# A change to a kernel

A Trainium2 kernel in raw Bass. Each change is traced through the code before it is run; then its result is given, and at the end why.

## The inputs

From the reference program:

~~~python
D_MODEL = 1024
BATCH = 1
SEQ = 512
DEPTH = 1
CHUNK = 64
QUERY_BLOCK = 2 * CHUNK
SB_HEADS = 8
SB_HEAD_DIM = 64
SB_WIDTH = SB_HEADS * SB_HEAD_DIM
CONV_GROUPS = 8
CONV_WIDTH = D_MODEL // 2
CONV_K = 3
N_BRANCHES = 2
IN_WIDTH = 3 * SB_WIDTH + 3 * CONV_WIDTH + N_BRANCHES * D_MODEL
PEER_HEADS = 8
PEER_QUERY_DIM = 256
PEER_HALF = PEER_QUERY_DIM // 2
N_KEYS = 128
N_EXPERTS = N_KEYS * N_KEYS
PEER_TOPK = 16
PEER_TOKEN_BLOCK = 128
RMS_EPS = 1e-6
kernel_name = 'hybrid_stickbreak_shortconv_peer'
_drawn_inputs = setup_inputs
def setup_inputs(seed: int = 0) -> dict:
    key = jax.random.key(seed)
    ks = jax.random.split(key, 16)
    f32 = jnp.float32
    nrm = lambda k, shape, s: jax.random.normal(k, shape, f32) * s
    return {
        'x': nrm(ks[0], (BATCH, SEQ, D_MODEL), 1.0),
        'norm_mix': 1.0 + nrm(ks[1], (DEPTH, D_MODEL), 0.02),
        'w_in': nrm(ks[2], (DEPTH, D_MODEL, IN_WIDTH), D_MODEL ** -0.5),
        'conv_w': nrm(ks[3], (DEPTH, CONV_K, 1, CONV_WIDTH), CONV_K ** -0.5),
        'conv_b': nrm(ks[4], (DEPTH, CONV_WIDTH), 0.01),
        'w_branch_a': nrm(ks[5], (DEPTH, SB_WIDTH, D_MODEL), SB_WIDTH ** -0.5),
        'w_branch_b': nrm(ks[6], (DEPTH, CONV_WIDTH, D_MODEL), CONV_WIDTH ** -0.5),
        'w_out': nrm(ks[7], (DEPTH, D_MODEL, D_MODEL), D_MODEL ** -0.5),
        'norm_ffn': 1.0 + nrm(ks[8], (DEPTH, D_MODEL), 0.02),
        'w_q': nrm(ks[9], (DEPTH, D_MODEL, PEER_HEADS * PEER_QUERY_DIM), D_MODEL ** -0.5),
        'sub_keys': nrm(ks[10], (DEPTH, PEER_HEADS, 2, N_KEYS, PEER_HALF), PEER_HALF ** -0.5),
        'expert_u': nrm(ks[11], (DEPTH, N_EXPERTS, D_MODEL), D_MODEL ** -0.5),
        'expert_v': nrm(ks[12], (DEPTH, N_EXPERTS, D_MODEL), PEER_HEADS ** -0.5),
        'final_norm': 1.0 + nrm(ks[13], (D_MODEL,), 0.02),
    }
def setup_inputs(seed=0):
    import zlib
    import numpy as np
    out = dict(_drawn_inputs(seed))
    spreads = {}
    factors = {'conv_b': 4.98, 'final_norm': 7.535, 'norm_ffn': 2.675}
    for name, (base, spread) in spreads.items():
        noise = np.random.default_rng([zlib.crc32(name.encode()), seed]).standard_normal(out[name].shape)
        drawn = base * np.exp(spread * noise) if base else spread * noise
        out[name] = __import__('jax').numpy.asarray(drawn.astype(out[name].dtype))
    for name, factor in factors.items():
        out[name] = (out[name] * factor).astype(out[name].dtype)
    return out
~~~

## The kernel

This version passes the check below. Parts that the changes do not touch are left out, as marked.

~~~python
from contextlib import ExitStack
import numpy as np
import concourse.bass as bass
from concourse import mybir
F = mybir.dt.float32
R = mybir.dt.float32r
U32 = mybir.dt.uint32
ALU = mybir.AluOpType
ACT = mybir.ActivationFunctionType
X = mybir.AxisListType.X
ds = bass.ds
P = 128
T = 512
D = 1024
NB = T // P
C = D // P
SBW = 512
CW = 512
HEADS = 8
PAIRS = HEADS // 2
HD = 64
CT = CW // P
KEYS = 128
LISTS = 16
TOPK = 16
# ... lines 26 to 30 left out
PRIMED = 1
AHEAD = 4
# ... lines 33 to 38 left out
DB = NB - 1
DT = DB * P
SPARSE = NB - 1
SLOTS = HEADS * TOPK
STEPS = KEYS
# ... lines 44 to 47 left out
    def put(self, name, kb, shape, dt=F):
        return self.nc.alloc_sbuf_tensor_at(name, shape, dt, offset=self.base + int(kb * KB))
def mix_program(nc, sem, psum, m, a, acc, sT, const, u_raw, u_in, u_view, ut_full, score, rank, gain, st):
# ... lines 51 to 93 left out
    S = {n: sem(n) for n in (
        "rows_in key_in sq_done var_ready root_ready xn_ready vec_T vec_in xT_full xT_hi xT_lo "
        "vT_full v_ready z_full z_copied abs_done soft_done sp_ready sp_hi sp_lo t_full "
        "t_used arg_ready att_ready av_full av_hi av_lo cv_y cv_hi cv_lo "
        "mg_sum mg_hi mg_lo oT_full x_added sum_consts xn_more scales "
        "key_T key_ready s_full s_out gain_in consts vchain vmax conv wcol made raw_b").split()}
# ... lines 100 to 104 left out
    x_in = [sem(f"x_in{b}") for b in range(NB)]
# ... lines 106 to 112 left out
    def mix_sync(sp_):
# ... lines 114 to 128 left out
        sp_.dma_start(gain[:], a["norm_ffn"].broadcast_to([P, D])).then_inc(S["gain_in"], 16)
# ... lines 130 to 143 left out
        for i in range(3):
            sp_.dma_start(u_raw[i][:].unsqueeze(1), u_view[:, i:i + 1, :]).then_inc(u_in[i], 16)
    def mix_gpsimd(pool):
# ... lines 147 to 162 left out
        def split(slot, r):
            pool.wait_ge(w_hi[slot], r + 1)
            nc.gpsimd.tensor_tensor(wl[slot][:], raw[slot][:], wh[slot][:].bitcast(F),
                                    ALU.subtract).then_inc(w_lo[slot], 1)
# ... lines 167 to 175 left out
    def mix_tensor(pe):
        def chunk(out, slot, hi, lo, i, at, first, last):
            for n, (w, x) in enumerate(((wh, hi), (wh, lo), (wl, hi))):
                done = nc.tensor.matmul(out, w[slot][:, at, :], x[:, i, :],
# ... lines 180 to 195 left out
        def norm_project(first, r, parts):
            ring = len(nb_ring)
            for ready, more, blocks in parts[:-1]:
                pe.wait_ge(S["xn_ready"], ready)
# ... lines 200 to 205 left out
            for c in range(C):
# ... lines 207 to 209 left out
                if c == 0:
                    ready, more, blocks = parts[-1]
                    pe.wait_ge(S["xn_ready"], ready)
# ... lines 213 to 219 left out
        def scores(p, e):
# ... lines 221 to 225 left out
            h = slice(e * HD, (e + 1) * HD)
            for kb, o in ROW.items():
                last = nc.tensor.matmul(zt[o // T][:, o % T:o % T + T - kb * P], kT[h, kb * P:(kb + 1) * P],
                                        qT[h, kb * P:], start=True, stop=True)
            last.then_inc(S["z_full"], 1)
        def sums(p, e):
# ... lines 232 to 234 left out
            for kb, o in ROW.items():
                for jb in range(kb, NB):
                    for half in (sph, spl):
                        last = nc.tensor.matmul(
                            zt[o // T][:, o % T + (jb - kb) * P:o % T + T - kb * P], (tri_r if jb == kb else ones_r)[:],
                            half[:, e, ROW[jb]:ROW[jb] + T - jb * P], start=(jb == kb and half is sph),
                            stop=(jb == NB - 1 and half is spl))
            last.then_inc(S["t_full"], 1)
# ... lines 243 to 252 stand in the diff
        def transpose_v(p):
            pe.wait_ge(taken[2], p * 2 + 1)
            for b in range(NB):
                last = nc.tensor.transpose(tp[:, b * P:(b + 1) * P], vT[:, b * P:(b + 1) * P], ident[:])
            last.then_inc(S["vT_full"], 1)
        pe.wait_ge(S["consts"], 1)
        pe.wait_ge(S["rows_in"], 64)
        nc.tensor.transpose(pj[0][:, 0:32], rows[:, :], ident[0:32, 0:32]).then_inc(S["vec_T"], 1)
        pe.wait_ge(S["vec_in"], 1)
        norm_project(0, 0, ((2, 0, (0, 1)), (3, 1, (2, 3)), (5, 1, range(NB))))
        def pair(p, r, before=None):
# ... lines 264 to 282 left out
        def gated(r, before=None):
# ... lines 284 to 332 left out
        def score_list(slot, i):
            pe.wait_ge(taken[slot], i + (L4 + C // 2 + 1))
            pe.wait_ge(S["s_out"], i * 2 + PRIMED)
            at = slice(i * 2 + slot, i * 2 + slot + 1) if isinstance(i, int) else ds(i * 2 + slot, 1)
# ... lines 337 to 350 left out
        last.then_inc(ut_full[0], 1)
# ... lines 352 to 354 left out
    def mix_scalar(act):
# ... lines 356 to 370 left out
        def softplus_hi(p, e):
            act.wait_ge(S["sp_ready"], p * 2 + e + 1)
            nc.scalar.activation(sph[:, e, :], sp[:, e, :], ACT.Copy).then_inc(S["sp_hi"], 1)
        def exps(p, e):
            act.wait_ge(S["arg_ready"], p * 2 + e + 1)
            nc.scalar.activation(z[:, e, :], z[:, e, :], ACT.Exp).then_inc(S["att_ready"], 1)
        def attention_hi(p):
            act.wait_ge(S["av_full"], p + 1)
            nc.scalar.activation(ath[:, ds(p, 1), :] if not isinstance(p, int) else ath[:, p:p + 1, :],
                                 av[:], ACT.Copy).then_inc(S["av_hi"], 1)
# ... lines 381 to 383 left out
        def high(slot, r):
            act.wait_ge(raw_in[slot], r * 16 + 16)
            act.wait_ge(tile_done[slot], r)
            nc.scalar.activation(wh[slot][:], raw[slot][:], ACT.Copy).then_inc(w_hi[slot], 1)
# ... lines 388 to 404 left out
        nc.scalar.activation(xn[:, NB - 1, 0:T], acc[:, NB - 1, 0:T], ACT.Copy, scale=rs[:, NB - 1:NB]).then_inc(S["xn_more"], 1)
# ... lines 406 to 409 left out
        def conv_hi(t):
            at = slice(t, t + 1) if isinstance(t, int) else ds(t, 1)
            act.wait_ge(S["cv_y"], t + 1)
            nc.scalar.activation(cvh[:, at, :], cy[:].unsqueeze(1), ACT.Copy).then_inc(S["cv_hi"], 1)
        def pair(p, r, before=None):
# ... lines 415 to 441 left out
        def gated(r, c, before=None):
# ... lines 443 to 457 left out
            at = slice(c, c + 1) if isinstance(c, int) else ds(c, 1)
# ... lines 459 to 461 left out
        gated(R0, 0, before=PAIRS - 1)
# ... lines 463 to 495 left out
        def copy_list(i, slot):
            act.wait_ge(S["s_full"], i * 2 + (slot + 1 + PRIMED))
            at = slice(i * 2 + slot, i * 2 + slot + 1) if isinstance(i, int) else ds(i * 2 + slot, 1)
# ... lines 499 to 521 left out
    def mix_vector(dve):
        done = [0]
# ... lines 524 to 599 left out
        def attention_lo(p):
            dve.wait_ge(S["av_hi"], p + 1)
            at = slice(p, p + 1) if isinstance(p, int) else ds(p, 1)
            nc.vector.tensor_tensor(atl[:, at, :], av[:].unsqueeze(1), ath[:, at, :].bitcast(F),
                                    ALU.subtract).then_inc(S["av_lo"], 1)
        wcol = m.put("wcol", 198.5, [P, 4])
        def convolve(t):
# ... lines 607 to 610 left out
            at = slice(t, t + 1) if isinstance(t, int) else ds(t, 1)
            nc.vector.tensor_copy(wcol[:].unsqueeze(2), cols[:, :, at]).then_inc(S["wcol"], 1)
# ... lines 613 to 615 left out
            nc.vector.tensor_tensor(cz[:, 2:2 + T], pj[2][:], cc[:], ALU.mult).then_inc(taken[2], 1)
# ... lines 617 to 620 left out
            nc.vector.tensor_tensor(cy[:], cy[:], cb[:], ALU.mult).then_inc(S["cv_y"], 1)
            dve.wait_ge(S["cv_hi"], t + 1)
            nc.vector.tensor_tensor(cvl[:, at, :], cy[:].unsqueeze(1), cvh[:, at, :].bitcast(F),
                                    ALU.subtract).then_inc(S["cv_lo"], 1)
        def pair(p, before=None):
# ... lines 626 to 641 left out
        with dve.Fori(0, C) as c:
# ... lines 643 to 645 left out
            nc.vector.tensor_tensor(ga[:], ga[:], pj[2][:], ALU.mult).then_inc(taken[2], 1)
# ... lines 647 to 649 left out
            nc.vector.tensor_tensor(mgl[:, ds(c, 1), :], ga[:].unsqueeze(1), mgh[:, ds(c, 1), :].bitcast(F),
                                    ALU.subtract).then_inc(S["mg_lo"], 1)
# ... lines 652 to 664 left out
        dve.wait_ge(S["sq_done"], 3 * NB)
# ... lines 666 to 673 left out
        nc.vector.tensor_single_scalar(gain[:], gain[:], NEWTON, ALU.mult).then_inc(S["gain_in"], 1)
# ... lines 675 to 680 left out
def rank_stage(nc, sem, m, score):
# ... lines 682 to 688 left out
    ranked = sem("ranked")
    EACH = 33
    best8, rest8 = slice(0, 8), slice(8, 16)
    flat_c, flat_l = (t[:].rearrange("p u x y -> p u (x y)") for t in (cand, cleft))
    def rank(dve, g, k):
# ... lines 694 to 703 left out
        if k == 0:
            for i, q, row, _ in parts:
                v.max(top[:, i, q, best8], row).then_inc(ranked, 1)
        elif k == 1:
            dve.wait_ge(ranked, n0 + 4)
            for i, q, row, place in parts:
                v.max_index(place[:, best8], top[:, i, q, best8], row).then_inc(ranked, 1)
        elif k == 2:
            for i, q, row, _ in parts:
                v.match_replace(left[:, i, q, :], top[:, i, q, best8], row, NEG).then_inc(ranked, 1)
        elif k == 3:
            dve.wait_ge(ranked, n0 + 12)
            for i, q, _, _ in parts:
                v.max(top[:, i, q, rest8], left[:, i, q, :]).then_inc(ranked, 1)
        elif k == 4:
            dve.wait_ge(ranked, n0 + 16)
            for i, q, _, place in parts:
                v.max_index(place[:, rest8], top[:, i, q, rest8], left[:, i, q, :]).then_inc(ranked, 1)
        elif k == 5:
            v.tensor_tensor(cand[:], top[:, :, 0, :].unsqueeze(3).broadcast_to([P, 2, TOPK, TOPK]),
                            top[:, :, 1, :].unsqueeze(2).broadcast_to([P, 2, TOPK, TOPK]), ALU.add).then_inc(ranked, 1)
        elif k == 6:
            dve.wait_ge(ranked, n0 + 21)
            for i in range(2):
                v.max(bests[i][:, best8], flat_c[:, i, :]).then_inc(ranked, 1)
        elif k == 7:
            dve.wait_ge(ranked, n0 + 23)
            for i in range(2):
                v.match_replace(flat_l[:, i, :], bests[i][:, best8], flat_c[:, i, :], NEG).then_inc(ranked, 1)
        elif k == 8:
            for i in range(2):
                v.max_index(pos[:, i, best8], bests[i][:, best8], flat_c[:, i, :]).then_inc(ranked, 1)
        elif k == 9:
            dve.wait_ge(ranked, n0 + 25)
            for i in range(2):
                v.max(bests[i][:, rest8], flat_l[:, i, :]).then_inc(ranked, 1)
        elif k == 10:
            dve.wait_ge(ranked, n0 + 29)
            for i in range(2):
                v.max_index(pos[:, i, rest8], bests[i][:, rest8], flat_l[:, i, :]).then_inc(ranked, 1)
        elif k == 11:
            dve.wait_ge(ranked, n0 + 31)
            v.tensor_single_scalar(both_picks[:, :, 0, :], pos[:], 4, ALU.logical_shift_right).then_inc(ranked, 1)
            v.tensor_single_scalar(both_picks[:, :, 1, :], pos[:], TOPK - 1, ALU.bitwise_and).then_inc(ranked, 1)
    return rank, ranked, EACH, best, picks
G4 = 4
ROUNDS = KEYS // G4 // 2
FIRST, EVERY = 12, 36
EACH_BLOCK = P // 8
BATCHES = DT // 8
def hot_step(k):
    return FIRST + EVERY * (k // EACH_BLOCK) + 2 * (k % EACH_BLOCK) + 2
HOT = {hot_step(k): k for k in range(BATCHES)}
# ... lines 757 to 767 stand in the diff
    GATED_IN[_n0 - 10] = (_b,)
# ... lines 769 to 787 stand in the diff
        k = x % RING if x < SLOTS else (x - SLOTS) % RING_D
        before = users.setdefault(k, [])
        plan.append((k, before[-1] + 1 if before else 0, len(before) + 1))
        before.append(x)
    return plan
PLAN = ring_plan()
def experts_program(nc, sem, psum, m, a, acc, sT, const, score, rank_of, gain, st, hd, gd, raw, u_in, u_view, ut_full, shared, out):
    rank, ranked, EACH, best, picks = rank_of
    scores_out, last_tile, tiles = shared
    ident, iota = const["ident"], const["iota"]
    xh, xl = sT
    uh = [m.put(f"uh{i}", 84 + 4 * i, [P, C, P], R) for i in range(2)]
    ul = [m.put(f"ul{i}", 92 + 4 * i, [P, C, P], R) for i in range(2)]
    hb = [m.put(f"hb{i}", 108 + 1.5 * i, [P, DT]) for i in range(2)]
# ... lines 802 to 809 stand in the diff
    gate_lo = m.put("gate_lo", 184.5, [P, DT])
    x3 = m.put("x3", 16, [P, C, T])[:, :, DT:T]
    acc3 = acc[:, SPARSE, :].rearrange("p (c f) -> p c f", c=C)
    index = m.put("index", 111, [P, SLOTS], U32)
    weight = m.put("weight", 111.5, [P, SLOTS])
    dots = m.put("dots", 186, [P, SLOTS])
    gate3 = m.put("gate3", 186.5, [P, SLOTS])
    ring = [m.put(f"ring{i}", kb, [P, D]) for i, kb in enumerate((187.75, 191.75, 195.75, 199.75, 203.75, 104, 180))]
    v_raw = [m.put(f"v_raw{i}", 52 + 16 * i, [P, G4, D]) for i in range(2)]
    vh = [m.put(f"vh{i}", kb, [P, G4, D], R) for i, kb in enumerate((112, 84))]
    vl = [m.put(f"vl{i}", kb, [P, G4, D], R) for i, kb in enumerate((128, 16))]
    dh = [m.put(f"dh{i}", kb, [P, G4, DT]) for i, kb in enumerate((144, 168))]
# ... lines 822 to 827 stand in the diff
    var, rs, tmp = (fst[:, i, :] for i in range(2, 5))
    last_block = ring[0]
    utp = psum[:, 6 * T:8 * T], psum[:, 0:2 * T]
    zb = [psum[:, (5 - i) * T:(6 - i) * T] for i in range(2)]
    gp = psum[:, 2 * T:4 * T]
    sums = [psum[:, i * T:(i + 1) * T] for i in range(2 * DB)]
    ut_hi, ut_lo, u_mm, h_done, h_out, hot_ready, hot_hi, hot_lo, g_full = (
# ... lines 835 to 841 stand in the diff
    v_in, dg_in, dh_in, v_hi, v_lo, w_f, w_hi, w_lo, mm_done = (
        [sem(f"d_{n}{i}") for i in range(2)] for n in ("v_in", "g_in", "h_in", "v_hi", "v_lo", "w_f", "w_hi", "w_lo", "mm_done"))
    Z = {n: sem("d_" + n) for n in "fn_in fn_neg sum_full sq root vchain scales normed half out var added".split()}
    hv = hd.rearrange("i (r s) t -> i r s t", s=2)
    uv = u_view.rearrange("i (r s) d -> i r s d", s=4)
    vv = a["expert_v"][0].rearrange("(i r j) d -> i r (j d)", r=KEYS // G4, j=G4)
    hg = hd.rearrange("i (r j) t -> i r (j t)", j=G4)
    gv = gd.rearrange("b i (r x) -> i b r x", x=G4 * 32)
    HALF = STEPS // 2
    ORDER = {SPARSE: 0, 0: 1, 1: 2, 2: 3}
    def experts_sync(sp_):
        for free in (*ut_full, *u_mm, *h_done, *g_full, S["g_evac"], S["g_sum"], *v_lo, *w_lo):
# ... lines 854 to 856 left out
        def load(r, buffers=range(4)):
            for s in buffers:
                sp_.wait_ge(ut_full[s % 2], r * 2 + s // 2)
                sp_.dma_start(raw[s][:].unsqueeze(1), uv[:, ds(r, 1), s, :]).then_inc(u_in[s], 16)
        def load_rows(s, at):
            sp_.dma_start(v_raw[s][:].rearrange("p j d -> p (j d)").unsqueeze(1), vv[:, at, :]).then_inc(v_in[s], 16)
        def load_part(s, j):
            sp_.dma_start(v_raw[s][:, j:j + 1, :], vv[:, s:s + 1, j * D:(j + 1) * D]).then_inc(v_part[s], 16)
        def send(q):
            sp_.wait_ge(S["g_sum"], 8 * q + 8 + PRIMED)
            sp_.dma_start(gd[:, :, :].rearrange("b p x -> p b x")[:, q:q + 1, :],
                          grid[:].rearrange("p j n -> p (j n)").unsqueeze(1)).then_inc(S["g_out"], 16)
        def load_acts(s, at):
            sp_.dma_start(dh[s][:].rearrange("p j t -> p (j t)").unsqueeze(1), hg[:, at, :]).then_inc(dh_in[s], 16)
        def load_gates(s, at):
            sp_.dma_start(dg[s][:].rearrange("p b j n -> p b (j n)"),
                          gv[:, :, at, :].rearrange("p b o x -> p b (o x)")).then_inc(dg_in[s], 16)
        sp_.wait_ge(last_tile, tiles)
        load(0, range(3, 4))
        for r in range(1, STEPS // 4):
            load(r, range(2))
# ... lines 878 to 895 stand in the diff
            for s in range(2):
                sp_.wait_ge(w_lo[s], r + PRIMED)
                load_acts(s, ds(r * 2 + s, 1))
# ... lines 899 to 904 stand in the diff
        sp_.wait_ge(Z["normed"], NB)
        sp_.dma_start(out[0, (DB - 1) * P:DB * P, T:D], acc[:, DB - 1, T:D]).then_inc(Z["out"], 16)
        sp_.wait_ge(Z["out"], (NB + 1) * 16)
    def experts_tensor(pe):
        def transposes(n, q=0):
            s = n % 2
            pe.wait_ge(u_in[n % 4], q * 16 + (n // 4 * 16 + 16))
# ... lines 912 to 914 left out
            last.then_inc(ut_full[s], 1)
# ... lines 916 to 927 left out
        def turn(b):
            pe.wait_ge(S["sel_ready"], b + 1)
            pe.wait_ge(S["g_evac"], b * (P // 4) + PRIMED)
            for n, bank in enumerate((gp[:, 0:P], gp[:, P:2 * P], gp[:, T:T + P])):
                last = nc.tensor.transpose(bank, sel[:, ORDER[b] % 2, n, :], ident[:])
            last.then_inc(S["selT_full"], 1)
        def spread(x, q=0):
            s, half = x // 2 % 2, x % 2
# ... lines 936 to 940 left out
            for n in range(4):
                at = 4 * half + n
# ... lines 943 to 961 left out
        def down(s, r, first=False, final=False):
            pe.wait_ge(v_lo[s], r + 1 + PRIMED)
            pe.wait_ge(w_lo[s], r + 1 + PRIMED)
            for k in range(2 * DB):
                b, half = k // 2, k % 2
                if first and k >= 4:
                    pe.wait_ge(h_done[5 - k], HALF + PRIMED)
# ... lines 969 to 974 left out
                if final:
                    last.then_inc(Z["sum_full"], 1)
# ... lines 977 to 986 left out
    def experts_scalar(act, last_list):
        def high(n):
            s, r = n % 2, n // 2
            act.wait_ge(ut_full[s], r + 1 + PRIMED)
            act.wait_ge(u_mm[s], r + PRIMED)
            nc.scalar.activation(uh[s][:].rearrange("p c f -> p (c f)"), utp[s], ACT.Copy).then_inc(ut_hi[s], 1)
        def gelu(n):
# ... lines 994 to 996 left out
            nc.scalar.activation(hb[s][:], zb[s][:, 0:DT], ACT.Gelu).then_inc(h_done[s], 1)
            act.wait_ge(h_done[s], r + 1 + PRIMED)
            act.dma_start(hv[:, r:r + 1, s, :], hb[s][:].unsqueeze(1)).then_inc(h_out[s], 16)
        def exps(*blocks):
            nc.scalar.preload_act_table_set("exp_and_others")
            for b in blocks:
                gates = sel[:, ORDER[b] % 2, 2, :]
                act.wait_ge(S["exp_in"], ORDER[b] + 1)
                nc.scalar.activation(gates, gates, ACT.Exp).then_inc(S["exp_out"], 1)
            nc.scalar.preload_act_table_set("gelu_and_others")
        def keep(b):
            act.wait_ge(S["selT_full"], b + 1)
            nc.scalar.activation(selT[:, :, b * P:(b + 1) * P], gp[:, 0:2 * P].rearrange("p (q t) -> p q t", q=2),
                                 ACT.Copy).then_inc(S["selT_in"], 1)
        def hi(k):
            s = k % 2
            act.wait_ge(S["hot_eq"], k + 1)
            for n in range(8):
                t = 8 * k + n
                last = nc.scalar.activation(hot[s][:, n, 1, :], hot[s][:, n, 2, :].bitcast(F), ACT.Copy,
                                            scale=gate_hi[:, t:t + 1].bitcast(F))
            last.then_inc(hot_hi[s], 1)
        def evac(x):
            k, half = x // 2, x % 2
            act.wait_ge(g_full[k % 2], k // 2 * 2 + half + 1 + PRIMED)
            if x >= 2:
                act.wait_ge(S["g_sum"], x - 1 + PRIMED)
            nc.scalar.activation(parts[half][:].rearrange("p n g k -> p (n g k)"), gp, ACT.Copy).then_inc(S["g_evac"], 1)
        def rows_hi(s, r):
            if isinstance(r, int) and r == 0:
                act.wait_ge(v_part[s], G4 * 16)
# ... lines 1028 to 1033 stand in the diff
        high(0)
        last_list()
        for n in range(STEPS):
            if n + 1 < STEPS:
                high(n + 1)
            if n in HOT:
                hi(HOT[n])
            gelu(n)
            if n in EXPS:
                exps(*EXPS[n])
            if n in SPREAD:
                evac(SPREAD[n])
            if n - FIRST in range(0, EVERY * DB, EVERY):
# ... lines 1047 to 1057 stand in the diff
            for s in range(2):
# ... lines 1059 to 1064 stand in the diff
        def root(n, b):
            act.wait_ge(Z["var"], n + 1)
            nc.scalar.activation(rs[:, b:b + 1], var[:, b:b + 1], ACT.Sqrt).then_inc(Z["root"], 1)
        nc.scalar.preload_act_table_set("sqrt_and_others")
        act.wait_ge(S["row_used"], 2 * SLOTS)
        square(SPARSE, 0)
        square(SPARSE, 1)
        root(0, SPARSE)
        for b in range(DB):
            for half in range(2):
                act.wait_ge(Z["added"], 2 * b + half + 1)
                square(b, half)
            root(b + 1, b)
        act.wait_ge(Z["scales"], NB)
        nc.scalar.activation(acc[:, DB - 1, 0:T], last_block[:, 0:T], ACT.Copy, scale=rs[:, DB - 1:DB]).then_inc(Z["half"], 1)
        act.wait_ge(Z["half"], 1)
        act.dma_start(out[0, (DB - 1) * P:DB * P, 0:T], acc[:, DB - 1, 0:T]).then_inc(Z["out"], 16)
    def experts_gpsimd(pool):
        tables = a["expert_u"][0], a["expert_v"][0]
        def fetch(x):
            k, used, _ = PLAN[x]
            if used:
                pool.wait_ge(S["row_used"], used)
            if k == 5:
                pool.wait_ge(ut_full[1], HALF + PRIMED)
            nc.gpsimd.indirect_dma_start(
                out=ring[k][:], out_offset=None, in_=tables[x // SLOTS],
                in_offset=bass.IndirectOffsetOnAxis(ap=index[:, x % SLOTS:x % SLOTS + 1], axis=0),
            ).then_inc(row_in[k], 16)
        def lo(k):
            s = k % 2
            pool.wait_ge(hot_hi[s], k // 2 + 1)
            low_ = hot[s][:, :, 2, :]
            nc.gpsimd.tensor_tensor(low_, low_.bitcast(F), gate_lo[:, 8 * k:8 * k + 8].unsqueeze(2).broadcast_to([P, 8, KEYS]),
                                    ALU.mult).then_inc(hot_lo[s], 1)
        def gather(x):
            n0 = x % 8 * 4
            pool.wait_ge(S["g_evac"], x + 1 + PRIMED)
            if x % 8 == 0 and x:
                pool.wait_ge(S["g_out"], (x // 8 + PRIMED) * 16)
# ... lines 1105 to 1115 stand in the diff
                gather(GATHER[n])
            if n in HOT:
                lo(HOT[n])
        for x in range(RING + rows_done(126), 2 * SLOTS):
            fetch(x)
    def experts_vector(dve):
        def low(n):
            s, r = n % 2, n // 2
            dve.wait_ge(ut_hi[s], r + 1)
            nc.vector.tensor_tensor(ul[s][:].rearrange("p c f -> p (c f)"), utp[s],
                                    uh[s][:].rearrange("p c f -> p (c f)").bitcast(F), ALU.subtract).then_inc(ut_lo[s], 1)
        def keys(b, p):
            half, q, nth = slice(p // 2 * 4, p // 2 * 4 + 4), p % 2, ORDER[b] * 4 + p
            of = picks[:, 0 if b == SPARSE or b == 1 else 1, half, :, :]
            view = eq[:].rearrange("p (h k) x -> p h k x", h=HEADS // 2)
            all_ = [P, HEADS // 2, TOPK, TOPK]
            if p == 0:
                dve.wait_ge(ranked, EACH * {SPARSE: 8, 0: 8, 1: 12, 2: 16}[b])
            if nth:
                dve.wait_ge(S["found"], nth)
            nc.vector.tensor_tensor(view, of[:, :, q, :].unsqueeze(3).broadcast_to(all_),
                                    iota[:, 0:TOPK].unsqueeze(1).unsqueeze(1).broadcast_to(all_),
                                    ALU.is_equal).then_inc(S["eq_hot"], 1)
            dve.wait_ge(S["eq_hot"], nth + 1)
            nc.vector.tensor_tensor(view, view, of[:, :, 2 + q, :].unsqueeze(2).broadcast_to(all_),
                                    ALU.mult).then_inc(S["eq_key"], 1)
            dve.wait_ge(S["eq_key"], nth + 1)
            nc.vector.tensor_reduce(sel[:, ORDER[b] % 2, q, p // 2 * 64:p // 2 * 64 + 64], eq[:], X,
                                    ALU.add).then_inc(S["found"], 1)
        def address():
            dve.wait_ge(S["found"], 4)
            nc.vector.scalar_tensor_tensor(index[:], sel[:, 0, 0, :], float(KEYS), sel[:, 0, 1, :], ALU.mult,
                                           ALU.add).then_inc(S["index_ready"], 1)
        def gate_in(b):
            gates = sel[:, ORDER[b] % 2, 2, :].rearrange("p (h k) -> p h k", h=HEADS)
            of = best[:, 0 if b == SPARSE or b == 1 else 1]
            nc.vector.tensor_tensor(gates, of, of[:, :, 0:1].broadcast_to([P, HEADS, TOPK]), ALU.subtract).then_inc(S["exp_in"], 1)
        def gate_out(b):
            n = ORDER[b]
            gates = sel[:, n % 2, 2, :].rearrange("p (h k) -> p h k", h=HEADS)
            dve.wait_ge(S["exp_out"], n + 1)
            nc.vector.tensor_reduce(total[:, 0, :], gates, X, ALU.add).then_inc(S["gate_norm"], 1)
            dve.wait_ge(S["gate_norm"], 2 * n + 1)
            nc.vector.reciprocal(total[:, 1, :], total[:, 0, :]).then_inc(S["gate_norm"], 1)
            dve.wait_ge(S["gate_norm"], 2 * n + 2)
            to = gate3[:].rearrange("p (h k) -> p h k", h=HEADS) if b == SPARSE else gates
            scaled = nc.vector.tensor_tensor(to, gates, total[:, 1, :].unsqueeze(2).broadcast_to([P, HEADS, TOPK]), ALU.mult)
            if b != SPARSE:
                dve.wait_ge(S["found"], 4 * n + 4)
                scaled.then_inc(S["sel_ready"], 1)
            else:
                scaled.then_inc(S["weighed"], 1)
        def split_gates(b):
            cols = slice(b * P, (b + 1) * P)
            dve.wait_ge(S["selT_full"], b + 1)
            nc.vector.tensor_copy(gate_hi[:, cols], gp[:, T:T + P]).then_inc(S["gate_split"], 1)
            dve.wait_ge(S["gate_split"], 2 * b + 1)
            nc.vector.tensor_tensor(gate_lo[:, cols], gp[:, T:T + P], gate_hi[:, cols].bitcast(F), ALU.subtract).then_inc(S["gate_split"], 1)
            dve.wait_ge(S["gate_split"], 2 * b + 2)
            dve.wait_ge(S["selT_in"], b + 1)
        def one_hots(k):
            s, cols = k % 2, slice(8 * k, 8 * k + 8)
            keys_ = iota[:].unsqueeze(1).broadcast_to([P, 8, KEYS])
            dve.wait_ge(g_full[s], k // 2 * 2 + PRIMED)
            nc.vector.tensor_tensor(hot[s][:, :, 2, :], selT[:, 1, cols].unsqueeze(2).broadcast_to([P, 8, KEYS]), keys_,
                                    ALU.is_equal).then_inc(S["hot_eq"], 1)
            nc.vector.tensor_tensor(hot[s][:, :, 0, :], selT[:, 0, cols].unsqueeze(2).broadcast_to([P, 8, KEYS]), keys_,
                                    ALU.is_equal).then_inc(hot_ready[s], 1)
        def row(x):
            slot, _, uses = PLAN[x]
            at = ring[slot][:].rearrange("p (c f) -> p c f", c=C)
# ... lines 1187 to 1193 stand in the diff
                    dve.wait_ge(S["row_used"], x)
                nc.vector.scalar_tensor_tensor(acc3, at, weight[:, k:k + 1], acc3, ALU.mult, ALU.add).then_inc(S["row_used"], 1)
# ... lines 1196 to 1201 stand in the diff
        def weights(s, r):
            dve.wait_ge(dh_in[s], r * 16 + 16)
            dve.wait_ge(dg_in[s], r * 16 + 16)
            w = dh[s][:].rearrange("p j (b n) -> p j b n", n=32)
# ... lines 1206 to 1217 stand in the diff
                t = n - (FIRST + EVERY * b - 34)
                if 0 <= t < 24:
                    for i in range(2 * t - 2, 2 * t + 2) if t % 2 else ():
                        rank(dve, 4 + 4 * b + i // 12, i % 12)
            if n in KEY_STEP:
                keys(*KEY_STEP[n])
            for b in GATED_IN.get(n, ()):
                gate_in(b)
            if n == KEYED[SPARSE][3]:
                dve.wait_ge(S["x3_ready"], 1)
                address()
            if n in GATED_OUT:
                gate_out(GATED_OUT[n])
            if n - FIRST - 1 in range(0, EVERY * DB, EVERY):
                split_gates((n - FIRST - 1) // EVERY)
            if n in HOT:
                one_hots(HOT[n])
# ... lines 1235 to 1250 stand in the diff
                dve.wait_ge(S["weighed"], 2)
            for x in range(rows_done(127 + z - 1), rows_done(127 + z)):
                row(x)
        for x in range(rows_done(127 + 2 * ROUNDS - 1), 2 * SLOTS):
            row(x)
        done = [0]
        def chain(ins):
            done[0] += 1
            ins.then_inc(Z["vchain"], 1)
            dve.wait_ge(Z["vchain"], done[0])
        def add(k):
            b, half = k // 2, k % 2
            dve.wait_ge(Z["sum_full"], k + 1)
            part = acc[:, b, half * T:(half + 1) * T]
            nc.vector.tensor_tensor(part, part, sums[k], ALU.add).then_inc(Z["added"], 1)
        def scale(n, b):
            va, r, t = (x[:, b:b + 1] for x in (var, rs, tmp))
            dve.wait_ge(Z["sq"], 2 * n + 2)
            nc.vector.scalar_tensor_tensor(va, ss[:, 0, b:b + 1], D * EPS, ss[:, 1, b:b + 1], ALU.add,
                                           ALU.add).then_inc(Z["var"], 1)
            dve.wait_ge(Z["root"], n + 1)
            chain(nc.vector.reciprocal(r, r))
            chain(nc.vector.scalar_tensor_tensor(t, va, r, r, ALU.mult, ALU.mult))
            nc.vector.scalar_tensor_tensor(r, t, -3.0, r, ALU.add, ALU.mult).then_inc(Z["scales"], 1)
            dve.wait_ge(Z["scales"], n + 1)
        def norm_out(n, b):
            scale(n, b)
            nc.vector.scalar_tensor_tensor(acc[:, b, :], acc[:, b, :], rs[:, b:b + 1], fnorm[:], ALU.mult,
                                           ALU.mult).then_inc(Z["normed"], 1)
        def weigh(half):
            at, b = slice(half * T, (half + 1) * T), DB - 1
            dve.wait_ge(Z["added"], 2 * b + half + 1)
            chain(nc.vector.tensor_tensor(last_block[:, at], acc[:, b, at], fnorm[:, at], ALU.mult))
        dve.wait_ge(Z["fn_in"], 16)
        nc.vector.tensor_single_scalar(fnorm[:], fnorm[:], NEWTON * D ** 0.5, ALU.mult).then_inc(Z["fn_neg"], 1)
        dve.wait_ge(Z["fn_neg"], 1)
# ... lines 1287 to 1296 left out
        nc.vector.tensor_single_scalar(acc[:, DB - 1, T:D], last_block[:, T:D], rs[:, DB - 1:DB], ALU.mult).then_inc(Z["normed"], 1)
    return {"sync": experts_sync, "gpsimd": experts_gpsimd, "tensor": experts_tensor, "scalar": experts_scalar,
            "vector": experts_vector}
def layer(nc, a, out):
    ctx = ExitStack()
    with ctx:
# ... lines 1303 to 1320 left out
        ut_full = [sem(f"ut_full{i}") for i in range(2)]
        rank_of = rank_stage(nc, sem, m, score)
        mix, *shared = mix_program(nc, sem, banks, m, a, acc, sT, const, u_raw, u_in, u_view, ut_full, score, rank_of[0], gain, st)
# ... lines 1324 to 1361 left out
~~~

## The check

Each version is built for the chip and then run in the instruction-level simulator with its race detector on. The run must end, and the outputs must be finite and agree with the reference within bounds. A version can fail by a data race, a semaphore race, a deadlock, NaN or inf, wrong values, a read of memory that it has not written, or a refusal by the build. The simulator fills memory that was never written with NaN and refuses most reads of bytes that still belong to an earlier tile.

## Change 1, to the kernel above

~~~diff
--- before.py
+++ after.py
@@ -243,10 +243,10 @@
         def outputs(p):
             pe.wait_ge(S["av_lo"], p + PRIMED)
             pe.wait_ge(S["v_ready"], p + 1)
-            for e in range(2):
-                h = slice(e * HD, (e + 1) * HD)
-                pe.wait_ge(S["att_ready"], p * 2 + e + 1)
-                for kb in range(NB):
+            pe.wait_ge(S["att_ready"], p * 2 + 2)
+            for kb in range(NB):
+                for e in range(2):
+                    h = slice(e * HD, (e + 1) * HD)
                     last = nc.tensor.matmul(av[h, kb * P:], v[:, kb, h], z[:, e, ROW[kb]:ROW[kb] + T - kb * P],
                                             start=(kb == 0), stop=(kb == NB - 1))
             last.then_inc(S["av_full"], 1)
@@ -757,11 +757,12 @@
 SPREAD = {hot_step(k) + 2 + h: 2 * k + h for k in range(BATCHES) for h in range(2)}
 GATHER = {hot_step(k) + 3 + h: 2 * k + h for k in range(BATCHES) for h in range(2)}
 SEND = {hot_step(4 * q + 3) + 4: q for q in range(BATCHES // 4)}
-V_EARLY = 22
-KEYED = {SPARSE: (3, 4, 5, 6), 0: (7, 8, 9, 10)}
-GATED_IN = {4: (SPARSE, 0)}
-EXPS = {7: (SPARSE, 0)}
-GATED_OUT = {8: SPARSE, 11: 0}
+AHEAD_AT = (12, 13, 14, 15, 19, 20, 22, 23)
+KEYED = {SPARSE: (4, 5, 6, 7), 0: (8, 9, 10, 11)}
+RANKED = (AHEAD, 9, 14, 19, 24)
+GATED_IN = {5: (SPARSE, 0)}
+EXPS = {8: (SPARSE, 0)}
+GATED_OUT = {10: SPARSE, 11: 0}
 for _b in range(1, DB):
     _n0 = FIRST + EVERY * _b
     KEYED[_b] = (_n0 - 9, _n0 - 7, _n0 - 5, _n0 - 3)
@@ -769,19 +770,23 @@
     EXPS[_n0 - 8] = (_b,)
     GATED_OUT[_n0 - 2] = _b
 KEY_STEP = {n: (b, p) for b, steps in KEYED.items() for p, n in enumerate(steps)}
+IN_UP = 120
 def rows_of(n):
     t = (n - FIRST - 2) % EVERY
-    if n < 11 or n in KEY_STEP:
+    if n < 12 or n in KEY_STEP or n > 125:
         return 0
-    if n in HOT or n in GATED_OUT or n in (FIRST + 1, FIRST + EVERY + 1):
+    if n in HOT or n in GATED_OUT or n == FIRST + 1 or n > 123:
         return 1
     if FIRST + 2 <= n < FIRST + 2 + EVERY + 24 and t < 24:
         return t % 4 // 3
-    return 2
+    if n > FIRST + EVERY * 2 and (n % 8 == 7 or n > 117 and n % 2):
+        return 1
+    return 3 if FIRST < n <= FIRST + EVERY * 2 and t > 32 and t < 35 else 2
 def rows_done(n):
     if n < 128:
-        return min(SLOTS, sum(rows_of(i) for i in range(n + 1)))
-    return SLOTS + (n - 127) * SLOTS // (2 * ROUNDS - 1)
+        return min(IN_UP, sum(rows_of(i) for i in range(n + 1)))
+    z = n - 127
+    return IN_UP + 4 * z if z <= 2 else SLOTS + (z - 2) * SLOTS // (2 * ROUNDS - 3)
 def ring_plan():
     plan, users = [], {}
     for x in range(2 * SLOTS):
@@ -802,8 +807,8 @@
     grid = m.put("grid", 112, [P, KEYS, 32])
     parts = [m.put(f"parts{i}", 128 + 4 * i, [P, 4, 2, KEYS]) for i in range(2)]
     hot = [m.put(f"hot{i}", 144 + 12 * i, [P, 8, 3, KEYS], R) for i in range(2)]
-    sel = m.put("sel", 52, [P, 2, 3, HEADS * TOPK])
-    total = m.put("total", 55, [P, 2, HEADS])
+    sel = m.put("sel", 80, [P, 2, 3, HEADS * TOPK])
+    total = m.put("total", 83, [P, 2, HEADS])
     eq = m.put("eq", 76, [P, HEADS * TOPK // 2, TOPK])
     selT = m.put("selT", 180, [P, 2, DT])
     gate_hi = m.put("gate_hi", 183, [P, DT], R)
@@ -822,6 +827,7 @@
     dg = [m.put(f"dg{i}", kb, [P, DT // 32, G4, 32]) for i, kb in enumerate((150, 174))]
     wh = [m.put(f"dwh{i}", kb, [P, G4, DT], R) for i, kb in enumerate((156, 32))]
     wl = [m.put(f"dwl{i}", kb, [P, G4, DT], R) for i, kb in enumerate((162, 38))]
+    x3_late = m.put("x3_late", 100, [P, C, P])
     fnorm = m.put("fnorm", 100, [P, D])
     fst = m.put("fst", 44, [P, 5, NB])
     ss = fst[:, 0:2, :]
@@ -835,7 +841,7 @@
         [sem(f"{n}{i}") for i in range(2)] for n in (
             "ut_hi", "ut_lo", "u_mm", "h_done", "h_out", "hot_ready", "hot_hi", "hot_lo", "g_full"))
     S = {n: sem(n) for n in (
-        "eq_hot eq_key found index_ready exp_in exp_out gate_norm sel_ready selT_full selT_in gate_split hot_eq "
+        "v_half eq_hot eq_key found index_ready exp_in exp_out gate_norm sel_ready selT_full selT_in gate_split hot_eq "
         "g_evac g_sum g_out x3_ready row_used dot_act weighed").split()}
     v_part = [sem(f"v_part{i}") for i in range(2)]
     row_in = [sem(f"row_in{i}") for i in range(RING_D)]
@@ -878,18 +884,20 @@
             if 4 * r - 4 in SEND:
                 send(SEND[4 * r - 4])
             load(r, range(2, 4))
-            if V_EARLY <= r < V_EARLY + 2 * G4:
-                if r == V_EARLY:
+            if r in AHEAD_AT:
+                i = AHEAD_AT.index(r)
+                if i in (0, G4):
+                    sp_.wait_ge(ranked, EACH * (12 + i))
+                elif i == G4 + 2:
                     sp_.wait_ge(S["selT_full"], DB)
-                load_part(*divmod(r - V_EARLY, G4))
-        for s in range(2):
-            load_acts(s, slice(s, s + 1))
+                load_part(*divmod(i, G4))
+        load_acts(0, slice(0, 1))
         sp_.wait_ge(S["g_out"], (DT // 32 + PRIMED) * 16)
-        for s in range(2):
-            load_gates(s, slice(s, s + 1))
+        load_gates(0, slice(0, 1))
         for s in range(2):
             sp_.wait_ge(ut_full[s], HALF + PRIMED)
-        sp_.dma_start(fnorm[:], a["final_norm"].unsqueeze(0).broadcast_to([P, D])).then_inc(Z["fn_in"], 16)
+        load_acts(1, slice(1, 2))
+        load_gates(1, slice(1, 2))
         for s in range(2):
             sp_.wait_ge(h_out[s], (HALF + PRIMED) * 16)
         with sp_.Fori(1, ROUNDS) as r:
@@ -899,6 +907,8 @@
                 load_gates(s, ds(r * 2 + s, 1))
                 sp_.wait_ge(v_lo[s], r + PRIMED)
                 load_rows(s, ds(r * 2 + s, 1))
+        sp_.wait_ge(S["row_used"], SLOTS)
+        sp_.dma_start(fnorm[:], a["final_norm"].unsqueeze(0).broadcast_to([P, D])).then_inc(Z["fn_in"], 16)
         for n, b in enumerate((SPARSE, *range(DB - 1))):
             sp_.wait_ge(Z["normed"], n + 1)
             sp_.dma_start(out[0, b * P:(b + 1) * P, :], acc[:, b, :]).then_inc(Z["out"], 16)
@@ -1028,6 +1038,10 @@
             else:
                 act.wait_ge(v_in[s], r * 16)
             nc.scalar.activation(vh[s][:], v_raw[s][:], ACT.Copy).then_inc(v_hi[s], 1)
+        def first_rows_hi(half, done):
+            at = slice(2 * half, 2 * half + 2)
+            act.wait_ge(v_part[0], G4 * 16)
+            nc.scalar.activation(vh[0][:, at, :], v_raw[0][:, at, :], ACT.Copy).then_inc(done, 1)
         def weights_hi(s, r):
             act.wait_ge(w_f[s], r + 1)
             nc.scalar.activation(wh[s][:], dh[s][:], ACT.Copy).then_inc(w_hi[s], 1)
@@ -1047,11 +1061,14 @@
                 keep((n - FIRST) // EVERY)
             if n == STEPS - 4:
                 act.wait_ge(S["g_out"], (DT // 32 + PRIMED) * 16)
-                rows_hi(0, 0)
+                first_rows_hi(0, S["v_half"])
+            if n == STEPS - 3:
+                first_rows_hi(1, v_hi[0])
             if n == STEPS - 2:
+                act.wait_ge(ut_full[0], HALF - 1 + PRIMED)
+                act.wait_ge(S["x3_ready"], 1)
+                nc.scalar.activation(x3_late[:], x3, ACT.Copy).then_inc(S["x3_ready"], 1)
                 weights_hi(0, 0)
-        act.wait_ge(S["row_used"], SLOTS)
-        nc.scalar.activation(dots[:], dots[:], ACT.Gelu).then_inc(S["dot_act"], 1)
         rows_hi(1, 0)
         weights_hi(1, 0)
         for r in range(1, ROUNDS):
@@ -1059,6 +1076,9 @@
                 act.wait_ge(mm_done[s], r)
                 rows_hi(s, r)
                 weights_hi(s, r)
+                if 2 * r + s == 3:
+                    act.wait_ge(S["row_used"], SLOTS)
+                    nc.scalar.activation(dots[:], dots[:], ACT.Gelu).then_inc(S["dot_act"], 1)
         def square(b, half):
             nc.scalar.activation(psum[:, 6 * T + half * T:7 * T + half * T], acc[:, b, half * T:(half + 1) * T], ACT.Square,
                                  accum_out=ss[:, half, b:b + 1]).then_inc(Z["sq"], 1)
@@ -1105,11 +1125,11 @@
             nc.gpsimd.tensor_tensor(grid[:, :, n0:n0 + 4].rearrange("p k n -> p n k"), parts[x % 2][:, :, 0, :],
                                     parts[x % 2][:, :, 1, :], ALU.add).then_inc(S["g_sum"], 1)
         for n in range(STEPS):
-            if n == 7:
+            if n == 8:
                 pool.wait_ge(S["index_ready"], 1)
                 for x in range(RING):
                     fetch(x)
-            elif n > 7:
+            elif n > 8:
                 for x in range(RING + rows_done(n - 2), RING + rows_done(n - 1)):
                     fetch(x)
             if n in GATHER:
@@ -1187,7 +1207,7 @@
             k = x % SLOTS
             dve.wait_ge(row_in[slot], uses * 16)
             if x < SLOTS:
-                nc.vector.scalar_tensor_tensor(at, at, 1.0, x3, ALU.mult, ALU.mult,
+                nc.vector.scalar_tensor_tensor(at, at, 1.0, x3 if x < IN_UP else x3_late[:], ALU.mult, ALU.mult,
                                                accum_out=dots[:, k:k + 1]).then_inc(S["row_used"], 1)
             else:
                 if x > SLOTS:
@@ -1196,6 +1216,10 @@
         def rows_lo(s, r):
             dve.wait_ge(v_hi[s], r + 1)
             nc.vector.tensor_tensor(vl[s][:], v_raw[s][:], vh[s][:].bitcast(F), ALU.subtract).then_inc(v_lo[s], 1)
+        def first_rows_lo(half, ready):
+            at = slice(2 * half, 2 * half + 2)
+            dve.wait_ge(ready, 1)
+            return nc.vector.tensor_tensor(vl[0][:, at, :], v_raw[0][:, at, :], vh[0][:, at, :].bitcast(F), ALU.subtract)
         def weights_lo(s, r):
             dve.wait_ge(w_hi[s], r + 1)
             nc.vector.tensor_tensor(wl[s][:], dh[s][:], wh[s][:].bitcast(F), ALU.subtract).then_inc(w_lo[s], 1)
@@ -1206,12 +1230,12 @@
             nc.vector.tensor_tensor(w, w, dg[s][:].rearrange("p b j n -> p j b n"), ALU.mult).then_inc(w_f[s], 1)
         for n in range(STEPS):
             low(n)
-            if n < 3:
+            if n < 4:
                 if n == 0:
                     dve.wait_ge(scores_out, LISTS + PRIMED)
-                for k in range((AHEAD, 13, 19)[n], (13, 19, 24)[n]):
+                for k in range(RANKED[n], RANKED[n + 1]):
                     rank(dve, HEADS - 2 + k // 12, k % 12)
-            elif n == 3:
+            elif n == 4:
                 nc.vector.scalar_tensor_tensor(x3, acc3, st[:, 3, SPARSE:SPARSE + 1], gain[:].rearrange("p (c f) -> p c f", c=C),
                                                ALU.mult, ALU.mult).then_inc(S["x3_ready"], 1)
             for b in (1, 2):
@@ -1235,16 +1259,18 @@
             for x in range(rows_done(n - 1), rows_done(n)):
                 row(x)
             if n == STEPS - 3:
+                first_rows_lo(0, S["v_half"])
+            elif n == STEPS - 2:
                 weights(0, 0)
-            if n == STEPS - 2:
-                dve.wait_ge(ut_full[1], HALF + PRIMED)
-                rows_lo(0, 0)
+            elif n == STEPS - 1:
+                first_rows_lo(1, v_hi[0]).then_inc(v_lo[0], 1)
         weights_lo(0, 0)
+        dve.wait_ge(S["x3_ready"], 2)
         for z in range(1, 2 * ROUNDS):
             weights(z % 2, z // 2)
             rows_lo(z % 2, z // 2)
             weights_lo(z % 2, z // 2)
-            if z == 1:
+            if z == 3:
                 dve.wait_ge(S["dot_act"], 1)
                 dve.wait_ge(S["weighed"], 1)
                 nc.vector.tensor_tensor(weight[:], dots[:], gate3[:], ALU.mult).then_inc(S["weighed"], 1)
~~~

### Trace

1. The hunks, in order.
 - `outputs`: one wait on `att_ready`, loops swapped to `kb` outer, `e` inner; bank `av`.
 - Schedule constants: `AHEAD_AT` replaces `V_EARLY`; `KEYED`, `GATED_IN`, `EXPS`, `GATED_OUT` move, and `RANKED` is new.
 - `rows_of`, `rows_done`, `IN_UP = 120`: new row counts per step.
 - `sel` and `total` move from 52/55 to 80/83 KiB.
 - `x3_late` at 100 KiB, over `fnorm`; semaphore `v_half`.
 - sync: `load_part` at new trips behind `ranked`; slot 1 acts and gates later; `fnorm` load after the row loop.
 - scalar: `first_rows_hi`, the `x3` copy, dots' Gelu moved to `2 * r + s == 3`.
 - gpsimd: first fetch at n=8.
 - vector: `x3`/`x3_late` choice, `first_rows_lo`, ranking over four steps, weight product at z=3.

2. `outputs`. Does interleaving two open groups in `av` clear partial sums? `e=0` writes partitions 0-63 and `e=1` 64-127. The Trainium skill's PSUM page says a `first_mm` clears the bank only in the quadrants written, and that groups in different quadrants are independent. `start=(kb == 0)` of `e=1` therefore leaves `e=0` intact. `att_ready` at `p * 2 + 2` covers both halves of `z`. Sound.

3. `sel` at 80: 2*3*128*4 = 3072 bytes, 80-83; `total` is 64 bytes at 83. `eq` ends at 80 and `uh0` begins at 84, so the new neighbours do not overlap. Both lie in `v_raw[1]` (68-84), row j=3. `load_part` index 7 reaches it at r=23, after `wait_ge(S["selT_full"], DB)` at r=22; that follows the last transposes, which follow block 2's `sel_ready`. `eq` (j=2) is loaded at r=22 behind the same wait. What held 80-84 earlier is left out; the first write to `sel` comes after `ranked >= EACH*8`.

4. The early loads. r=12 waits `ranked >= 396`, r=19 waits 528. Per group the increments are 4+4+4+4+4+1+2+2+2+2+2+2 = 33. Block 1 ranking runs at n=14..37, block 2 at n=50..73. At r=12 the sync queue has already seen step 47's `ut_full`, so the 396 needs only vector step 37; at r=19 (steps to 79) it needs step 73. No cycle. What stands at 52-76 is in left-out lines.

5. Keys and gates. `RANKED` gives k=4..8, 9..13, 14..18, 19..23 over n=0..3, complete. `x3` is written at n=4; `keys(SPARSE, 0)` waits for rank at n=4; `gate_in` at n=5; `address` at n=7 waits `found >= 4`; gpsimd waits `index_ready` at n=8. `exps` on ACT at n=8 needs `exp_in` 2, from n=5. `gate_out(SPARSE)` at 10 and `gate_out(0)` at 11 follow, the latter with `found >= 8` met by the n=11 `keys`. Ordered.

6. First V rows. ACT at n=124 waits `g_out` and `v_part[0] >= 64`, writes half of `vh[0]`, and bumps `v_half`; at n=125 the other half bumps `v_hi[0]`. The vector engine takes them at n=125 and n=127, and only the second bumps `v_lo[0]`, to PRIMED+1, which is what `down` awaits at r=0. Vector is strict FIFO, so the second increment follows the first write. `v_hi[0]` still counts one for r=0.

7. Dots' Gelu at r=1, s=1 waits `row_used >= 128`; vector reaches 128 by z=2 if `rows_done(129)` is 128: 120 + 8 = 128. At z=3 it waits `dot_act`. ACT's earlier steps need `w_f` and `mm_done` only from earlier z. No deadlock. `rows_done(190)` = 128 + 61*128//61 = 256.

8. Do the steps really deliver 120 rows before `x3` dies? Sum `rows_of`:
 - n=12: t=34, but `FIRST < n` is false: 2. n=13: 1. Total 3.
 - n=14..37: 12 even HOT steps at 1, and odd steps with t%4==3 (t=3,7,...,23) 6. Total 21.
 - n=38,40,42,44 HOT: 4; 39,41,43,45 keys: 0. Total 25.
 - n=46: 1. n=47, 48 (t=33, 34): 3 each. n=49: 1. Total 33.
 - n=50..73: 18. Total 51. n=74..81: 4. Total 55.
 - n=82: 1. n=83, 84: 3 each. n=85: 2. Total 64.
 - n=86..116 even, 16 HOT: 16. Odd 87..115, 15 steps: 87, 95, 103, 111 give 1, eleven give 2: 26. Total 106.
 - n=117: 2; 118: 2; 119: 1; 120: 2; 121: 1; 122: 2; 123: 1; 124: 1; 125: 1. Total 119. n=126, 127: 0.

9. The same sum on the old code checks the method: n=11 gives 1, 47, 48 and 83..85 give 2, odds 30, 117..127 twenty-two; total 129, capped at 128. That agrees with the old constant. The new total of 119 falls one short of `IN_UP`, and `min(IN_UP, ...)` cannot raise it.

10. Consequence. `rows_done(127)` = 119 and `rows_done(128)` = 124, so at z=1 the rows are 119..123. For x=119 the operand is `x3 if x < IN_UP else x3_late[:]`, that is `x3`. Before it, in the same z=1 trip, `rows_lo(1, 0)` writes `vl[1]`, placed at 16 KiB with 4*1024*4 = 16 KiB, bytes 16-32. `x3` is the slice `[:, :, DT:T]` of a tile at 16 KiB, 8*512*4 = 16 KiB. All of `x3` is overwritten by low parts of expert rows. Row 119's dot is then the expert row against those residues, close to zero.
 The ring fetches use the same `rows_done`, so nothing hangs, and every byte read is written and finite. No NaN arises there.

11. How large is it? Slot 119 is head 7, rank 7, for all 128 tokens of block SPARSE. `dots[:, 119]` passes Gelu and multiplies `gate3`, so one expert's contribution is effectively lost. With `norm_ffn` scaled by 2.675 the true dot has a spread of a few units; a gate of some hundredths and V entries near 0.35 leave an error near a percent of the output there, more for some tokens. The hi/lo splits throughout suggest bounds well below that, though the bounds are not printed.

12. `x3_late`, 8*128*4 = 4 KiB, is 100-104, and `ring[5]` begins at 104. ACT copies after `ut_full[0] >= HALF - 1 + PRIMED` (even steps to 124) and `x3_ready >= 1`; vector waits `x3_ready >= 2` before z=1, which also orders the copy before `vl[1]`. Rows 120..127 read it, and `fnorm` lands only after `row_used >= SLOTS`. Which staging buffer lies at 100 is left out, so that wait cannot be fully closed.

13. Removing ACT's `row_used` wait before `rows_hi(1, 0)`: `vh[1]` at 84-100 covers `uh` and `ul`, last read by the step 127 matmuls; `gelu(127)` consumes their result first, though its wait lines are left out. Probably closed.

14. Weighing: the certain fault is row 119 reading `x3` after `vl[1]` has replaced it, on every schedule. The bytes there are by then `vl[1]`'s, finite but not `x3`'s values for block SPARSE. The unseen owner of 100-104 is only a possible race. The forecast is a mismatch with the reference; the main doubt is whether the bounds would absorb one lost expert.

Verdict before the run: it gives wrong values (chance of passing: 20 in 100).

### Result

The version passed the check. It also gave the right result on a Trainium2 chip.

## Why change 1 passed

A near version deadlocked:

~~~text
DeadlockException: Deadlock detected!
simulate(): machine quiescent with 7 timeline(s) still parked — deadlock:
  Core 0: DVE waits for an instruction of its own.
  The program has branches, so an instruction said to be still to come may never run.
  Core 0: DVE is stuck at I-8252 (Reciprocal, kernel.py:1160): gate_norm (Sem200) is 1 and must be >= 3. DVE I-8252 (Reciprocal, kernel.py:1160) would add 1, but DVE is stuck at it; 6 more instructions would add to it.
[cut]
~~~

From that version to this one (the hunks that bear on the fault; 10 others are left out):

~~~diff
--- before.py
+++ after.py
@@ -758,10 +758,10 @@
 GATHER = {hot_step(k) + 3 + h: 2 * k + h for k in range(BATCHES) for h in range(2)}
 SEND = {hot_step(4 * q + 3) + 4: q for q in range(BATCHES // 4)}
-V_EARLY = 22
+AHEAD_AT = (12, 13, 14, 15, 19, 20, 22, 23)
 KEYED = {SPARSE: (4, 5, 6, 7), 0: (8, 9, 10, 11)}
 RANKED = (AHEAD, 9, 14, 19, 24)
 GATED_IN = {5: (SPARSE, 0)}
 EXPS = {8: (SPARSE, 0)}
-GATED_OUT = {11: 0, 12: SPARSE}
+GATED_OUT = {10: SPARSE, 11: 0}
 for _b in range(1, DB):
     _n0 = FIRST + EVERY * _b
@@ -771,17 +771,21 @@
     GATED_OUT[_n0 - 2] = _b
 KEY_STEP = {n: (b, p) for b, steps in KEYED.items() for p, n in enumerate(steps)}
+IN_UP = 120
 def rows_of(n):
     t = (n - FIRST - 2) % EVERY
-    if n < 12 or n in KEY_STEP:
+    if n < 12 or n in KEY_STEP or n > 125:
         return 0
-    if n in HOT or n in GATED_OUT or n in (FIRST + 1, FIRST + EVERY + 1):
+    if n in HOT or n in GATED_OUT or n == FIRST + 1 or n > 123:
         return 1
     if FIRST + 2 <= n < FIRST + 2 + EVERY + 24 and t < 24:
         return t % 4 // 3
-    return 2
+    if n > FIRST + EVERY * 2 and (n % 8 == 7 or n > 117 and n % 2):
+        return 1
+    return 3 if FIRST < n <= FIRST + EVERY * 2 and t > 32 and t < 35 else 2
 def rows_done(n):
     if n < 128:
-        return min(SLOTS, sum(rows_of(i) for i in range(n + 1)))
-    return SLOTS + (n - 127) * SLOTS // (2 * ROUNDS - 1)
+        return min(IN_UP, sum(rows_of(i) for i in range(n + 1)))
+    z = n - 127
+    return IN_UP + 4 * z if z <= 2 else SLOTS + (z - 2) * SLOTS // (2 * ROUNDS - 3)
 def ring_plan():
     plan, users = [], {}
@@ -1189,5 +1208,5 @@
             dve.wait_ge(row_in[slot], uses * 16)
             if x < SLOTS:
-                nc.vector.scalar_tensor_tensor(at, at, 1.0, x3, ALU.mult, ALU.mult,
+                nc.vector.scalar_tensor_tensor(at, at, 1.0, x3 if x < IN_UP else x3_late[:], ALU.mult, ALU.mult,
                                                accum_out=dots[:, k:k + 1]).then_inc(S["row_used"], 1)
             else:
~~~

The place that could most easily break is the order of the two `gate_out` calls. `gate_out` counts `gate_norm` by `ORDER`, where `SPARSE` is 0 and block 0 is 1. After its reduce it waits for `2 * n + 1`, and after its reciprocal for `2 * n + 2`. Block 0 therefore needs 3 and then 4, and two of those must come from `SPARSE`. The passing version has `GATED_OUT = {10: SPARSE, 11: 0}`, so the Vector engine makes counts 1 and 2 for `SPARSE`, then 3 and 4 for block 0.

The near version has `GATED_OUT = {11: 0, 12: SPARSE}`. At step 11 block 0's reduce raises `gate_norm` to 1 and its reciprocal waits for 3, while the missing increments stand later on the same queue. That is the message: `gate_norm (Sem200) is 1 and must be >= 3`, with DVE stuck at its own `Reciprocal`. The deciding rule comes from the code, and the message confirms it.

The second risk is `x3`, which `rows_lo(1, 0)` overwrites through `vl[1]` at z=1. It holds because the steps deliver exactly `IN_UP = 120` rows by n=125, and rows 120 to 127 take `x3_late[:]`. No run shows that version with a short count.

The trace in hindsight. Step 8 went wrong at "n=49: 1". The diff replaces `n in (FIRST + 1, FIRST + EVERY + 1)` by `n == FIRST + 1`, so 49 is no longer a special step. There t is 35, outside both `t < 24` and `t > 32 and t < 35`, so the last line returns 2. The running total is 34 after n=49 and exactly 120 after n=125.

Step 9 then treated the recount of the old code, which is right at 129, as proof of the method. It could not test the line that had changed. A total one short of the constant `IN_UP` was a sign to recount that line. Steps 10, 11 and 14 rest on the missing row and fall with it: x=119 is consumed before z=1. The passing version does not have that fault.

Step 5 closed `gate_out(SPARSE)` and `gate_out(0)` with "Ordered" without counting `gate_norm` against `ORDER`. That count is the one the near version fails.

Three smaller slips leave their conclusions standing. In step 4, `load(19)` waits for `ut_full` counts up to 39, which is step 75 and not 79; step 73 is still covered. In step 7, `ROUNDS` is `KEYS // G4 // 2`, which is 16, so the last trip is z=31 and the sum is `rows_done(158)` = 128 + 29*128//29 = 256, not the figures with 190 and 61. Step 7 also says that ACT needs `w_f` only from earlier z, but `weights_hi(1, 1)` needs the `w_f` of z=3 itself; there is no deadlock because the Vector engine issues `weights` before it waits for `dot_act`.

To carry over. When a change moves steps in a static schedule, check that calls which wait on one cumulative semaphore still run in the order their index assumes. When a hand count of that schedule misses a new constant by one, recount the special-case conditions that the diff edited before calling it a fault.
